# A change to a kernel

A Trainium2 kernel in raw Bass. Each change is traced through the code before it is run; then its result is given, and at the end why.

## The inputs

From the reference program:

~~~python
D_MODEL = 1024
BATCH = 1
SEQ = 1024
DEPTH = 1
CHUNK = 64
D_RNN = 1280
N_LRU_BLOCKS = 16
LRU_BLOCK = D_RNN // N_LRU_BLOCKS
CONV_WIDTH = 4
LRU_C = 8.0
N_HEADS = 16
N_KV_HEADS = 4
HEAD_DIM = 64
Q_GROUP = N_HEADS // N_KV_HEADS
WINDOW = 128
WINDOW_CHUNKS = WINDOW // CHUNK
D_ATTN = N_HEADS * HEAD_DIM
D_KV = N_KV_HEADS * HEAD_DIM
D_FF = ((-(-8 * D_MODEL // 3)) + 255) // 256 * 256
RMS_EPS = 1e-6
IN_SPLITS = [D_RNN, D_RNN, D_ATTN, D_KV, D_KV, D_MODEL, D_MODEL]
D_IN = sum(IN_SPLITS)
kernel_name = "hybrid_rglru_swa_sink_alibi_sandwich"
_drawn_inputs = setup_inputs
def setup_inputs(seed: int = 0) -> dict:
    key = jax.random.key(seed)
    ks = jax.random.split(key, 24)
    f32 = jnp.float32
    L = DEPTH
    def nrm(k, shape, fan_in):
        return jax.random.normal(k, shape, f32) * (fan_in ** -0.5)
    def gain(k, shape):
        return 1.0 + 0.05 * jax.random.normal(k, shape, f32)
    u = jax.random.uniform(ks[9], (L, D_RNN), f32, 0.9, 0.999)
    a0 = u ** (1.0 / LRU_C)
    lru_lambda = jnp.log(a0) - jnp.log1p(-a0)
    return {
        "x": jax.random.normal(ks[0], (BATCH, SEQ, D_MODEL), f32),
        "norm_pre_mix": gain(ks[1], (L, D_MODEL)),
        "w_in": nrm(ks[2], (L, D_MODEL, D_IN), D_MODEL),
        "conv_w": nrm(ks[3], (L, CONV_WIDTH, D_RNN), CONV_WIDTH),
        "conv_b": 0.02 * jax.random.normal(ks[4], (L, D_RNN), f32),
        "w_rg": nrm(ks[5], (L, N_LRU_BLOCKS, LRU_BLOCK, LRU_BLOCK), LRU_BLOCK),
        "b_rg": 0.02 * jax.random.normal(ks[6], (L, D_RNN), f32),
        "w_ig": nrm(ks[7], (L, N_LRU_BLOCKS, LRU_BLOCK, LRU_BLOCK), LRU_BLOCK),
        "b_ig": 0.02 * jax.random.normal(ks[8], (L, D_RNN), f32),
        "lru_lambda": lru_lambda,
        "attn_sinks": 0.5 * jax.random.normal(ks[10], (L, N_HEADS), f32),
        "w_lru_br": nrm(ks[11], (L, D_RNN, D_MODEL), D_RNN),
        "w_attn_br": nrm(ks[12], (L, D_ATTN, D_MODEL), D_ATTN),
        "b_gate": 0.02 * jax.random.normal(ks[13], (L, 2 * D_MODEL), f32),
        "w_out": nrm(ks[14], (L, D_MODEL, D_MODEL), D_MODEL),
        "norm_post_mix": gain(ks[15], (L, D_MODEL)),
        "norm_pre_ffn": gain(ks[16], (L, D_MODEL)),
        "w_ffn_gate": nrm(ks[17], (L, D_MODEL, D_FF), D_MODEL),
        "w_ffn_up": nrm(ks[18], (L, D_MODEL, D_FF), D_MODEL),
        "w_ffn_down": nrm(ks[19], (L, D_FF, D_MODEL), D_FF),
        "norm_post_ffn": gain(ks[20], (L, D_MODEL)),
    }
def setup_inputs(seed=0):
    import zlib
    import numpy as np
    out = dict(_drawn_inputs(seed))
    spreads = {}
    factors = {'b_rg': 8.0, 'b_ig': 8.0, 'b_gate': 8.0}
    for name, (base, spread) in spreads.items():
        noise = np.random.default_rng([zlib.crc32(name.encode()), seed]).standard_normal(out[name].shape)
        drawn = base * np.exp(spread * noise) if base else spread * noise
        out[name] = __import__('jax').numpy.asarray(drawn.astype(out[name].dtype))
    for name, factor in factors.items():
        out[name] = (out[name] * factor).astype(out[name].dtype)
    return out
~~~

## The kernel

This version passes the check below. Parts that the changes do not touch are left out, as marked.

~~~python
from contextlib import ExitStack
import numpy as np
import concourse.bass as bass
from concourse import mybir
F32 = mybir.dt.float32
F32R = mybir.dt.float32r
ACT = mybir.ActivationFunctionType
ALU = mybir.AluOpType
AX_X = mybir.AxisListType.X
P = 128
D = 1024
KD = D // P
SEQ = 1024
T = 512
HALVES = SEQ // T
# ... lines 16 to 26 left out
D_FF = 2816
KF = D_FF // P
EPS = 1e-6
LRU_C = 8.0
MASKED = -1e30
RING = 4
CAP = 4 * P
# ... lines 34 to 43 left out
DOWN = [4, 4, 4, 4, 3, 3]
# ... lines 45 to 52 left out
BASE = []
# ... lines 54 to 57 left out
N_MIX = _n
# ... lines 59 to 61 left out
N_UP = 7 * KF
DOWN_BLOCKS = len(DOWN) * KD
# ... lines 64 to 78 left out
def op_slot(n):
    return (n - N_MIX + 2) % RING
# ... lines 81 to 88 left out
N_DOWN = [N_MIX + N_UP + DOWN_BLOCKS * _h for _h in range(HALVES)]
assert (N_UP + 2) % RING == 0 and DOWN_BLOCKS % RING == 0 and EARLY % 2
assert later_base(EARLY) == early_base(EARLY) and later_base(KF) == N_DOWN[0]
PARAMS = {}
_at = 0
for _name, _w in [("g_pre_mix", KD), ("g_post_mix", KD), ("g_pre_ffn", KD), ("g_post_ffn", KD),
                  ("conv_w", TAPS * KR), ("conv_b", KR), ("lam", KR), ("sink", 8),
                  ("b_rg", KR), ("b_ig", KR), ("b_gate_lru", KD), ("b_gate_attn", KD)]:
    PARAMS[_name] = _at
    _at += _w
N_PARAMS = _at
# ... lines 100 to 105 stand in the diff
        cursor = [0]
        def at(name, shape, dt, offset=None):
            size = 4 * int(np.prod(shape[1:]))
            size = (size + 31) // 32 * 32
            if offset is None:
                offset = cursor[0]
                cursor[0] += size
            return nc.alloc_sbuf_tensor_at(name, shape, dt, offset=offset + sbuf0)
        def sem(name):
            return ctx.enter_context(nc.semaphore(name))
        sbuf0 = (nc.sbuf_base + 31) // 32 * 32
        w_raw = at("w_raw", [P, RING, CAP], F32)
        w_hi = at("w_hi", [P, RING, CAP], F32R)
        w_lo = at("w_lo", [P, RING, CAP], F32R)
# ... lines 120 to 123 left out
        ones = at("ones", [P, P], F32)
        ones_r = at("ones_r", [P, P], F32R)
        eye = at("eye", [P, P], F32)
# ... lines 127 to 130 left out
        dev = at("dev", [P, T // P], F32)
        stat = at("stat", [P, 6, 8], F32)
        acc = at("acc", [P, T], F32)
        acc_lo = at("acc_lo", [P, T], F32R, cursor[0])
        sq = at("sq", [P, T], F32)
        acc_hi_a = at("acc_hi_a", [P, T], F32R, cursor[0])
        rstd_a = at("rstd_a", [P, T], F32)
        acc_hi_b = at("acc_hi_b", [P, T], F32R, cursor[0])
        rstd_b = at("rstd_b", [P, T], F32)
# ... lines 140 to 146 left out
        h_hi = at("h_hi", [P, KD, T], F32R)
        x1_all = at("x1_all", [P, KD, T], F32, reg_h)
        h_lo = at("h_lo", [P, KD, T], F32R)
        rows = at("rows", [P, KD, T], F32)
# ... lines 151 to 188 left out
        f0_low = KF - KD
# ... lines 190 to 199 left out
        f1 = at("f1", [P, 3 * KD, T], F32R, reg_b + 2 * quad)
        f1_f = at("f1_f", [P, 3 * KD, T], F32, reg_b + 2 * quad)
        x1_fin = at("x1_fin", [P, KD, T], F32, reg_b + 5 * quad)
        u4, u2, u3, c22 = rstd_a[:], rstd_b[:], acc[:], sq[:]
        def f0_tile(t):
            return f0[:, t, :] if t < f0_low else rows[:, t - f0_low, :]
        def f0_lo(t):
            return f0_r[:, t, :] if t < f0_low else rows_r[:, t - f0_low, :]
        def f0_hi(t):
            if t < 2:
                return tmp_r[:, t, :]
            if t < K2:
                return alibi_r[:, t - 2, :]
            if t < KD:
                return h_lo[:, t - K2, :]
# ... lines 215 to 220 stand in the diff
            if t < 4:
                return f1[:, KF + t - 2, :]
            return h_hi[:, t - K2, :] if t < KD else f0_hi(t - KD)
        def early_raw(n):
            i = n - N_MIX
            return w_raw[:, i, :] if i < RING else w_ring[:, RING + i % RING, :]
        def a11_raw(t):
            return xs[:, 0, :] if t % 2 else w_raw[:, 2, :]
        def a12_raw(t):
            return w_ring[:, 0, :] if t == 1 else w_raw[:, 0, :]
        def a21_raw(t):
            return w_ring[:, 1, :] if t == 1 else w_raw[:, 1, :]
        def a22_raw(t):
            return xs[:, 1, :] if t % 2 else w_raw[:, 3, :]
# ... lines 235 to 241 left out
        f1_d = nc.dram_tensor("f1_scratch", (KF, P, T), F32).ap()
        assert sbuf0 + cursor[0] <= nc.sbuf_usable_end, (sbuf0 + cursor[0], nc.sbuf_usable_end)
        ps = ctx.enter_context(nc.psum_tensor("ps", [P, 8, 512], F32))
        BK_STAT = 3
        BK_RSTD = 4
# ... lines 247 to 250 left out
        BK_S, BK_PT, BK_PV = 2, 4, 6
        w_loaded = [sem(f"w_loaded{i}") for i in range(RING)]
# ... lines 253 to 256 left out
        x1_all_loaded = sem("x1_all_loaded")
        alibi_loaded = sem("alibi_loaded")
        xs_loaded = [sem(f"xs_loaded{i}") for i in range(2)]
        x1_stored, out_stored = sem("x1_stored"), sem("out_stored")
        w_hi_made, w_lo_made = sem("w_hi_made"), sem("w_lo_made")
        blocks_done = sem("blocks_done")
        prep_act, prep_dve, zeroed = sem("prep_act"), sem("prep_dve"), sem("zeroed")
        squared, summed, stat_mm, dev_made, rstd_made = (
            sem("squared"), sem("summed"), sem("stat_mm"), sem("dev_made"), sem("rstd_made"))
        acc_hi_made, acc_lo_made = sem("acc_hi_made"), sem("acc_lo_made")
        summed_0 = sem("summed_0")
        diag_made, spread, rstd_copied = sem("diag_made"), sem("spread"), sem("rstd_copied")
# ... lines 269 to 291 left out
        row_out = sem("row_out")
# ... lines 293 to 300 left out
        u2_made, u3_made, c22_made, c21_made, c12_made, sc_made = (
            sem("u2_made"), sem("u3_made"), sem("c22_made"), sem("c21_made"), sem("c12_made"),
            sem("sc_made"))
        f0_made, f1_made, f1_stored = sem("f0_made"), sem("f1_made"), sem("f1_stored")
        f1_loaded = [sem(f"f1_loaded{i}") for i in range(4)]
        h1_made, t1_made, t2_made, t3_made, t4_made, t_hi_made, t_lo_made = (
            sem("h1_made"), sem("t1_made"), sem("t2_made"), sem("t3_made"), sem("t4_made"),
            sem("t_hi_made"), sem("t_lo_made"))
# ... lines 309 to 314 stand in the diff
                eng.wait_ge(s, value)
        def own_wait(eng):
            eng.sem_inc(waits_closed, 1)
        def uc_of(q):
            return ps[:, BK_UC[q], :]
        def col(name, t, n=1):
            return par[:, bass.ds(t + PARAMS[name], n)]
        def half_col(name, t):
# ... lines 323 to 329 left out
        def rd(ap):
            return ap.bitcast(F32)
        def sum_base(n):
            return (KD + 1) * (n - 1)
        def acc_hi_of(n):
            return acc_hi_b if n in (1, 3, 5) else acc_hi_a
        def rstd_of(n):
            return rstd_b if n in (1, 3, 5) else rstd_a
# ... lines 338 to 351 left out
        def _(sp_eng):
            def load(dram, g, sizes, n):
                off = 0
                for b, size in enumerate(sizes):
                    wait_pos(sp_eng, w_lo_made, n + b - RING + 1)
                    sp_eng.dma_start(w_raw[:, b % RING, 0:size * P],
                                     dram[g, :, off:off + size * P]).then_inc(w_loaded[b % RING], 16)
                    off += size * P
            def load_gates(dram, g, sizes, n, i0):
                off, i, half = 0, i0, slice(0, P // 2)
                for b, size in enumerate(sizes):
                    s = b % RING
                    wait_pos(sp_eng, w_lo_made, n + b - RING + 1)
                    if size == 4:
                        sp_eng.dma_start(w_raw[:, s, 0:CAP], dram[g, :, off:off + CAP])\
                            .then_inc(w_loaded[s], 16)
                    elif i in MIXED:
# ... lines 369 to 372 left out
                        sp_eng.dma_start(w_raw[:, s, 0:P], dram[g, :, off + P:off + 2 * P])\
                            .then_inc(w_loaded[s], 16)
                    else:
                        at0 = off + (size - 2) * P
                        sp_eng.dma_start(w_raw[:, s, 0:2 * P], dram[g, :, at0:at0 + 2 * P])\
                            .then_inc(w_loaded[s], 16)
                    off += size * P
                    i += size < 4 and sizes[b - 1] < 4
            def stream(stages, bases):
                for name, sizes, groups in stages:
# ... lines 383 to 385 left out
                    first = 1 if base == 0 else 0
# ... lines 387 to 397 left out
            for t in range(KD):
                sp_eng.dma_start(rows[:, t, :], x_d[0][t]).then_inc(x0_loaded[t], 16)
            sp_eng.dma_start(par[:], par_d).then_inc(par_loaded, 16)
            sp_eng.dma_start(eye[:], eye_d).then_inc(par_loaded, 16)
# ... lines 402 to 404 left out
            def load_early(n, t, q):
                i = n - N_MIX
                if i < RING:
                    sp_eng.wait_ge(w_lo_made, n - RING + 1)
                elif i < 2 * RING:
                    sp_eng.wait_ge(blocks_done, N_MIX)
                else:
                    sp_eng.wait_ge(w_lo_made, n - RING + 1)
# ... lines 413 to 426 left out
            def load_p1(t):
                if t < 2:
                    sp_eng.wait_ge(p1_stored[0], 16 * ((EARLY + 1) // 2))
                    sp_eng.wait_ge(p1_stored[1], 16 * (EARLY // 2))
                else:
                    sp_eng.wait_ge(c11_made, t - 1)
                sp_eng.dma_start(p1_raw(t), p1_d[t]).then_inc(p1_loaded[t % 2], 16)
            load_early(first_op(0), 0, 0)
            for t in range(1, EARLY):
                load_early(first_op(t), t, 0)
                load_early(second_op(t - 1), t - 1, 1)
                if t == 4:
                    sp_eng.wait_ge(w_lo_made, N_MIX + RING)
# ... lines 440 to 443 left out
                if t == 9:
                    load_a21(1)
                    load_a12(1)
                    sp_eng.wait_ge(added, 2 * KD)
# ... lines 448 to 452 left out
            for t in range(2, KF):
                sp_eng.wait_ge(w_lo_made, op_at("a22", t - 2) + 1)
                load_a22(t)
                sp_eng.wait_ge(w_lo_made, op_at("s4", t - 2) + 1)
                load_a11(t)
                sp_eng.wait_ge(s_made, 4 * before(t) + 4)
                if before(t) >= EARLY:
                    sp_eng.wait_ge(w_lo_made, op_at("a12", t - 1) + 1)
                load_a12(t)
                sp_eng.wait_ge(w_lo_made, op_at("s3", before(t)) + 1)
                load_a21(t)
                if t < EARLY:
                    load_p1(t)
            sp_eng.wait_ge(w_lo_made, N_DOWN[0])
# ... lines 467 to 472 stand in the diff
            nc.gpsimd.memset(u_carry[:], 0.0).then_inc(zeroed, 1)
            nc.gpsimd.memset(h_carry[:], 0.0).then_inc(zeroed, 1)
            nc.gpsimd.memset(rd(k_hi[:, :, 0:CH]), 0.0).then_inc(zeroed, 1)
            nc.gpsimd.memset(rd(k_lo[:, :, 0:CH]), 0.0).then_inc(zeroed, 1)
            nc.gpsimd.memset(rd(v_hl[0:CH, 0, :, :]), 0.0).then_inc(zeroed, 1)
            def split(sizes, n, turn):
                for b, size in enumerate(sizes):
                    s, w = b % RING, slice(0, size * P)
                    pool.wait_ge(w_loaded[s], (turn + b // RING + 1) * 16)
                    wait_pos(pool, blocks_done, n + b - RING + 1)
                    own_wait(pool)
                    nc.gpsimd.tensor_scalar(w_hi[:, s, w], w_raw[:, s, w], 1.0, 0.0,
                                            ALU.mult, ALU.add).then_inc(w_hi_made, 1)
                    pool.wait_ge(w_hi_made, n + b + 1)
                    nc.gpsimd.tensor_tensor(w_lo[:, s, w], w_raw[:, s, w], rd(w_hi[:, s, w]),
                                            ALU.subtract).then_inc(w_lo_made, 1)
            used = [0] * RING
            def split_gates(sizes, n, i0):
                i = i0
                for b, size in enumerate(sizes):
                    s, w = b % RING, slice(0, (4 if size == 4 else 2) * P)
                    pool.wait_ge(w_loaded[s], (n // RING + b // RING + 1) * 16)
                    if size < 4 and i in MIXED:
# ... lines 496 to 498 left out
                    nc.gpsimd.tensor_scalar(w_hi[:, s, w], w_raw[:, s, w], 1.0, 0.0,
                                            ALU.mult, ALU.add).then_inc(w_hi_made, 1)
                    pool.wait_ge(w_hi_made, n + b + 1)
                    nc.gpsimd.tensor_tensor(w_lo[:, s, w], w_raw[:, s, w], rd(w_hi[:, s, w]),
                                            ALU.subtract).then_inc(w_lo_made, 1)
                    i += size < 4 and sizes[b - 1] < 4
            def stream(stages, bases):
                for name, sizes, groups in stages:
# ... lines 507 to 509 left out
                    first = 1 if base == 0 else 0
# ... lines 511 to 525 left out
            def split_up(n, src):
                s = op_slot(n)
                pool.wait_ge(blocks_done, n - 1 if n < N_MIX + 2 else n - RING + 1)
                nc.gpsimd.tensor_scalar(w_hi[:, s, :], src, 1.0, 0.0, ALU.mult, ALU.add)\
                    .then_inc(w_hi_made, 1)
                pool.wait_ge(w_hi_made, n + 1)
                nc.gpsimd.tensor_tensor(w_lo[:, s, :], src, rd(w_hi[:, s, :]), ALU.subtract)\
                    .then_inc(w_lo_made, 1)
# ... lines 534 to 565 left out
            for t in range(EARLY, KF):
                pool.wait_ge(*a11_there(t))
                split_up(op_at("a11", t), a11_raw(t))
                split_sum("s2", t, 2, s2_raw(t))
                pool.wait_ge(*a12_there(t))
                split_up(op_at("a12", t), a12_raw(t))
                split_sum("s3", t, 3, a21_raw(t))
                split_sum("s1", t, 1, s1_raw(t))
# ... lines 574 to 591 stand in the diff
            def project(bank, n, slot, sizes, hi, lo, ready=None, tiles=None, inner=None,
                        inner_at=0):
                total, k = sum(sizes), 0
                out = ps[:, bank, :] if isinstance(bank, int) else ps[:, bass.ds(bank, 1), :]
                for b, size in enumerate(sizes):
                    pe.wait_ge(w_lo_made, n + b + 1)
                    s = (slot + b) % RING
                    for q in range(size):
                        if ready:
                            pe.wait_ge(ready[0], ready[1] + k + 1)
                        w = slice(q * P, (q + 1) * P)
                        kk = tiles[k] if tiles else k
                        if hi is q_hi:
                            x_hi, x_lo = q_tile(hi, kk // 2, kk % 2), q_tile(lo, kk // 2, kk % 2)
                        elif isinstance(kk, int):
                            x_hi, x_lo = hi[:, kk, :], lo[:, kk, :]
                        else:
                            x_hi, x_lo = hi[:, bass.ds(kk, 1), :], lo[:, bass.ds(kk, 1), :]
                        mm(out, w_hi[:, s, w], x_hi, start=(k == 0), stop=False)
                        mm(out, w_hi[:, s, w], x_lo, start=False, stop=False)
                        last = mm(out, w_lo[:, s, w], x_hi, start=False,
                                  stop=(k == total - 1))
                        k += 1
                    last.then_inc(blocks_done, 1)
                    if inner and b == inner_at:
                        inner()
            def narrow_sum(part, start, stop):
                for m in range(T // P):
                    last = mm(ps[:, m, 0:2], part[:, m * P:(m + 1) * P], ones[:, 0:2],
                              start=start, stop=stop)
                if stop:
                    last.then_inc(stat_mm, 1)
            def spread_rstd(done):
                pe.wait_ge(diag_made, done)
                mm(ps[:, BK_RSTD, :], ones[:], rstd_a[:], start=True, stop=True).then_inc(spread, 1)
            def stat_sum(n):
                pe.wait_ge(acc_hi_made, n + 1)
                pe.wait_ge(acc_lo_made, n)
                wait_pos(pe, dev_made, n)
                wait_pos(pe, biased, NCH * min((n + 1) // 2, HALVES))
                mm(ps[:, BK_STAT, :], ones_r[:], acc_hi_of(n)[:], start=True, stop=False)
                mm(ps[:, BK_STAT, :], ones_r[:], acc_lo[:], start=False, stop=True).then_inc(stat_mm, 1)
            def gates(h, j, n, slot):
# ... lines 635 to 642 left out
                for g in range(2):
                    s, out = (slot + g) % RING, ps[:, 4 + g, :]
                    pe.wait_ge(w_lo_made, n + g + 1)
                    for k in range(2):
# ... lines 647 to 655 left out
                        last = mm(out, w_lo[:, s, w], x_hi, start=False, stop=(k == 1))
                    last.then_inc(blocks_done, 1)
            def head(h, j, ready):
                n = BASE[h]["head"] + 4 * j
                wait_pos(pe, row_out, 2 * (BK_Y[j] + 1) * h)
                for b in range(2):
                    for u, bank in enumerate((BK_U[j], BK_Y[j])):
                        pe.wait_ge(w_lo_made, n + 2 * b + u + 1)
                        for q in range(4):
# ... lines 665 to 670 left out
                            last = mm(ps[:, bank, :], w_lo[:, s, w], h_hi[:, k, :], start=False,
                                      stop=(k == KD - 1))
                        last.then_inc(blocks_done, 1)
            def recurrent(h):
# ... lines 675 to 678 left out
                for j in range(2, KR):
                    n, slot = 6 * (j - 2) + BASE[h]["step"], 6 * (j - 2)
# ... lines 681 to 685 left out
            def kvq(h):
                n, n_v, n_q = BASE[h]["tail"], BASE[h]["v"], BASE[h]["q"]
                wait_pos(pe, row_out, 2 * KD * h)
# ... lines 689 to 698 left out
                for b in range(4):
                    pe.wait_ge(w_lo_made, n_v + b + 1)
                    for m in range(4):
                        out = ps[:, BK_V[m], 0:D_KV]
                        for q in range(2):
# ... lines 704 to 708 left out
                            last = mm(out, h_hi[:, k, t], w_lo[:, b, w], start=False, stop=(k == KD - 1))
# ... lines 710 to 720 left out
            def scores(h, c):
# ... lines 722 to 726 left out
                for p in range(PAIRS):
                    for b in range(2):
# ... lines 729 to 732 left out
                        last = mm(out, q_lo[:, t, cq], kd_hi[:, p, :, :], start=False, stop=True)
                last.then_inc(qk_done, 1)
            def turn_probs(h, c):
# ... lines 736 to 738 left out
                for i in range(8):
                    last = nc.tensor.transpose(ps[:, BK_PT + i // 4, (i % 4) * P:(i % 4 + 1) * P],
                                               prob[:, i, :], eye[:])
                last.then_inc(pt_done, 1)
            def weigh_values(h, c):
# ... lines 744 to 746 left out
                for half in range(2):
                    for p in range(PAIRS):
# ... lines 749 to 752 left out
                        last = mm(out, v, pt_lo[:, t, :], start=False, stop=True)
# ... lines 754 to 807 left out
            def product(n, slot, x, first, bank):
                pe.wait_ge(w_lo_made, n + 1)
                x_hi, x_lo = x
                for q in range(K2):
# ... lines 812 to 814 left out
                    last = mm(ps[:, bank, :], w_lo[:, slot, w], x_hi[:, k, :], start=False,
                              stop=(q == K2 - 1))
                last.then_inc(blocks_done, 1)
            h0 = (h_hi, h_lo)
            x_t1, x_t2, x_t3, x_t4, x_b22 = [(x[:, 0], x[:, 1]) for x in (t1, t2, t3, t4, b22)]
            def early(n, first):
                i = n - N_MIX
                if i < 3:
                    pe.wait_ge(row_out, 2 * (KD + i + 1))
# ... lines 824 to 852 left out
            def seven(t, parity, slot):
                n, bank = later_base(t), 4 * (parity % 2)
# ... lines 855 to 884 left out
            def down_tile(t, n, slot, hi, lo, ready):
                out = ps[:, t, :] if isinstance(t, int) else ps[:, bass.ds(t, 1), :]
                k = 0
                for b, size in enumerate(DOWN):
                    pe.wait_ge(w_lo_made, n + b + 1)
                    s = (slot + b) % RING
                    for q in range(size):
                        if ready is not None:
                            pe.wait_ge(f_lo_made, ready + k + 1)
                        w = slice(q * P, (q + 1) * P)
                        mm(out, w_hi[:, s, w], hi(k), start=(k == 0), stop=False)
                        mm(out, w_hi[:, s, w], lo(k), start=False, stop=False)
                        last = mm(out, w_lo[:, s, w], hi(k), start=False, stop=(k == KF - 1))
                        k += 1
                    last.then_inc(blocks_done, 1)
            def ffn_down(h):
                n, size = N_DOWN[h], len(DOWN)
                if h == 0:
                    pe.wait_ge(c12_made, KF - 1)
                    hi, lo = f0_hi, f0_lo
                else:
                    pe.wait_ge(row_out, 2 * (2 * KD + 1))
                    hi, lo = f1_hi, lambda k: f1[:, k, :]
                down_tile(0, n, 0, hi, lo, KF * h)
                if h == 0:
                    pe.wait_ge(c12_made, KF)
                else:
                    pe.wait_ge(row_out, 2 * 3 * KD)
                    stat_sum(6)
# ... lines 914 to 923 stand in the diff
            pe.wait_ge(summed_0, KD - 1)
            narrow_sum(acc, True, True)
            spread_rstd(1)
            for h in range(HALVES):
                recurrent(h)
                kvq(h)
                pe.wait_ge(par_loaded, 32)
                attention(h)
                attn_branch(h)
                out_tiles(BASE[h]["o"], UNIT, mg_hi, mg_lo, (gb_made, KD * (h + 1)),
                          (attn_part, KD * (h + 1)), (mg_lo_made, KD * h, 2 + 2 * h))
# ... lines 935 to 946 stand in the diff
            def load_xs(s, t, src):
                act.dma_start(xs[:, t % 2, :], src[t]).then_inc(xs_loaded[t % 2], 16)
            def deviation(n):
                act.wait_ge(stat_mm, n + 1)
                fn(rstd_of(n)[:], ps[:, BK_STAT, :], ACT.Sqrt, bias=eps_ap, scale=1.0 / D)\
                    .then_inc(dev_made, 1)
            def acc_hi(n):
                act.wait_ge(summed, sum_base(n + 1))
                fn(acc_hi_of(n)[:], acc[:], ACT.Copy).then_inc(acc_hi_made, 1)
            def narrow_deviation(n):
                act.wait_ge(stat_mm, n + 1)
                fn(dev.rearrange("p (m o) -> p m o", o=1), ps[:, 0:4, 0:1], ACT.Sqrt, bias=eps_ap,
                   scale=1.0 / D).then_inc(dev_made, 1)
            def square(n, t, src):
                wait_pos(act, summed, t + (sum_base(n) + 1))
                fn(sq[:], src, ACT.Square).then_inc(squared, 1)
            def norm_hi(k, t):
                act.wait_ge(normed, KD * k + t + 1)
                fn(h_hi[:, t, :], h_raw(k, t), ACT.Copy).then_inc(h_hi_made, 1)
            def conv_in(h, j, done, q, bank=0):
# ... lines 967 to 970 left out
                fn(u_raw[:, 0:TAPS - 1], u_carry[:, bass.ds(j, 1), :], ACT.Copy).then_inc(u_ctx, 1)
                fn(u_raw[:, TAPS - 1:], ps[:, bank, :], ACT.Copy).then_inc(u_copied, 1)
# ... lines 973 to 976 left out
                act.wait_ge(u_copied, J * 2 + (2 if bank == BK_UC[q] else 1))
                own_wait(act)
                fn(uc_of(q), u_raw[:, 0:T], ACT.Identity, bias=col("conv_b", j),
                   scale=col("conv_w", j)).then_inc(tap0, 1)
            def conv_hi(h, j, q):
                act.wait_ge(taps, (j + KR * h) * 3 + 3)
                fn(uc_hi[:, q, :], uc_of(q), ACT.Copy).then_inc(uc_hi_made, 1)
# ... lines 984 to 990 left out
            def gate_fns(h, j, n):
# ... lines 992 to 1000 left out
                fn(g_a[:], g_r[:], ACT.Exp, bias=sp[:, 0, bass.ds(j, 1)],
                   scale=sp[:, 0, bass.ds(j, 1)]).then_inc(exp_made, 1)
                fn(g_r[:], g_r[:], ACT.Tanh, bias=sp2[:, bass.ds(j, 1)],
                   scale=sp2[:, bass.ds(j, 1)]).then_inc(th_made, 1)
            def gate_root(h, j):
                J = j + KR * h
                act.wait_ge(th_made, J + 1)
                fn(g_s[:], g_r[:], ACT.Sqrt).then_inc(root_made, 1)
            def gelu(h, j, done, q, bank=2):
                J = j + KR * h
                act.wait_ge(blocks_done, done)
                fn(gy[:, q, :], ps[:, bank, :], ACT.Gelu_apprx_tanh).then_inc(gelu_made, 1)
            def decay(h, j):
                act.wait_ge(amp_made, j + KR * h + 1)
                act.wait_ge(loss_made, j + KR * h + 1)
                fn(g_a[:], g_r[:], ACT.Identity, bias=one_ap, scale=-1.0).then_inc(a_made, 1)
            def lru_out_hi(h, j):
                act.wait_ge(lru_made, j + KR * h + 1)
                own_wait(act)
                fn(lru_hi[:, bass.ds(j, 1), :], g_h[:], ACT.Copy).then_inc(lru_hi_made, 1)
            def recurrent(h):
# ... lines 1022 to 1029 left out
                else:
# ... lines 1031 to 1033 left out
                    fn(sp[:, 1, :], sp[:, 0, :], ACT.Exp, scale=-1.0).then_inc(prep_act, 1)
# ... lines 1035 to 1107 left out
            def attention(h):
# ... lines 1109 to 1114 left out
                def gate(c, C):
# ... lines 1116 to 1118 left out
                    fn(xs[:, 0, :], ps[:, 0, :], ACT.Tanh, bias=half_col("b_gate_lru", c),
                       scale=0.5).then_inc(ga_made, 1)
# ... lines 1121 to 1152 left out
            def attn_branch(h):
                def tile(c, C):
# ... lines 1155 to 1158 left out
                    fn(tmp[:, 0, :], ps[:, 0, :], ACT.Tanh, bias=half_col("b_gate_attn", c),
                       scale=0.5).then_inc(gb_made, 1)
# ... lines 1161 to 1168 left out
            def row_tile(n, t, done, to=rows):
                act.wait_ge(blocks_done, done)
                bank = ps[:, bass.ds(t, 1), :]
# ... lines 1172 to 1206 left out
            one_ap, eps_ap = 1.0, EPS
# ... lines 1208 to 1263 left out
            def t_hi(made, x, raw, k):
                act.wait_ge(made, k + 1)
                fn(x[:, 0, k, :], raw[:, 1, k, :], ACT.Copy).then_inc(t_hi_made, 1)
            def f0_split(t):
                act.wait_ge(f0_made, t + 1)
                fn(f0_hi(t), f0_tile(t), ACT.Copy).then_inc(f_hi_made, 1)
            def f1_split(t):
                act.wait_ge(f1_loaded[t // 6], 16)
                if t >= KD:
                    act.wait_ge(blocks_done, N_DOWN[1] - len(DOWN) + (t - KD) // 4 + 1)
                fn(f1_hi(t), f1_f[:, t, :], ACT.Copy).then_inc(f_hi_made, 1)
# ... lines 1275 to 1305 left out
            for k in range(K2):
                act.wait_ge(h1_made, k + 1)
                fn(b22[:, 0, k, :], rows[:, K2 + k, :], ACT.Copy).then_inc(t_hi_made, 1)
# ... lines 1309 to 1320 left out
            act.wait_ge(w_lo_made, op_at("s3", 1) + 1)
# ... lines 1322 to 1344 left out
            for k in range(2 * KD, KF - 1):
                f0_split(k)
            gate_1(t)
            f0_split(KF - 1)
            f1_out(t)
            act.wait_ge(blocks_done, N_DOWN[0])
            act.wait_ge(f1_stored, 16 * KF)
            for i in range(4):
                lo, up = 6 * i, min(6 * i + 6, KF)
                act.dma_start(f1_f[:, lo:up, :], f1_d[lo:up].rearrange("k p t -> p k t"))\
                    .then_inc(f1_loaded[i], 16)
            row_tile(6, 0, N_DOWN[0] + len(DOWN), rows0)
            row_tile(6, 1, N_DOWN[0] + 2 * len(DOWN), rows0)
            for t in range(KD):
                f1_split(t)
            with act.Fori(2, KD - 1) as t:
                row_tile(6, t, t * len(DOWN) + (N_DOWN[0] + len(DOWN)), rows0)
            for t in range(KD, KF):
                f1_split(t)
            row_tile(6, KD - 1, N_DOWN[1], rows0)
            acc_hi(6)
            act.wait_ge(blocks_done, N_DOWN[1])
            act.wait_ge(x1_stored, 2 * 16 * KD)
            for t in range(KD):
                act.dma_start(x1_fin[:, t, :], x1_d[1][t]).then_inc(x1_all_loaded, 16)
# ... lines 1370 to 1376 stand in the diff
                        act.wait_ge(added, 2 * KD + c + 1)
# ... lines 1378 to 1393 stand in the diff
            def open_sum(n):
                wait_pos(dve, stat_mm, n)
                wait_pos(dve, summed, sum_base(n))
                nc.vector.memset(acc[:], 0.0).then_inc(summed, 1)
            def split_acc(n):
                dve.wait_ge(acc_hi_made, n + 1)
                dve.wait_ge(summed, sum_base(n + 1))
                tt(acc_lo[:], acc[:], rd(acc_hi_of(n)[:]), ALU.subtract).then_inc(acc_lo_made, 1)
            def add_square(n, t, sem_value):
                dve.wait_ge(*sem_value)
                dve.wait_ge(summed, t + (sum_base(n) + 1))
                tt(acc[:], acc[:], sq[:], ALU.add).then_inc(summed, 1)
            def invert(n):
                dve.wait_ge(dev_made, n + 1)
                nc.vector.reciprocal(rstd_of(n)[:], rstd_of(n)[:]).then_inc(rstd_made, 1)
            def normalise(k, gain, rstd, src, loaded):
                for t in range(KD):
# ... lines 1411 to 1413 left out
                    stt(h_raw(k, t), src(t), col(gain, t), rstd, ALU.mult, ALU.mult)\
# ... lines 1415 to 1425 left out
            def conv(h, j, q):
                J = j + KR * h
                dve.wait_ge(tap0, J + 1)
                for k in range(1, TAPS):
                    if k > 1:
                        dve.wait_ge(taps, J * 3 + (k - 1))
                    stt(uc_of(q), u_raw[:, k:k + T], col("conv_w", j + KR * k), uc_of(q),
                        ALU.mult, ALU.add).then_inc(taps, 1)
# ... lines 1434 to 1438 left out
            def recurrence(h, j, q):
                J = j + KR * h
                dve.wait_ge(i_made, J + 1)
                stt(uc_of(q), g_i[:], 1.0, uc_of(q), ALU.add, ALU.mult).then_inc(iu_made, 1)
                dve.wait_ge(exp_made, J + 1)
                dve.wait_ge(root_made, J + 1)
                stt(g_r[:], g_a[:], 1.0, g_r[:], ALU.add, ALU.mult).then_inc(loss_made, 1)
                stt(g_s[:], g_a[:], 1.0, g_s[:], ALU.add, ALU.mult).then_inc(amp_made, 1)
                dve.wait_ge(amp_made, J + 1)
                dve.wait_ge(iu_made, J + 1)
                stt(uc_of(q), g_s[:], 0.5, uc_of(q), ALU.mult, ALU.mult).then_inc(b_made, 1)
                dve.wait_ge(b_made, J + 1)
                dve.wait_ge(a_made, J + 1)
                nc.vector.tensor_tensor_scan(g_h[:], g_a[:], uc_of(q), h_carry[:, bass.ds(j, 1)],
                                             ALU.mult, ALU.add).then_inc(scanned, 1)
# ... lines 1454 to 1458 left out
                tt(g_h[:], g_h[:], gy[:, q, :], ALU.mult).then_inc(lru_made, 1)
# ... lines 1460 to 1465 left out
            def recurrent(h):
# ... lines 1467 to 1469 left out
                if h:
                    invert(2)
                    dve.wait_ge(rstd_made, 3)
# ... lines 1473 to 1475 left out
                for kd in (kd_hi, kd_lo):
                    for half in range(2):
                        r = slice(64 * half, 64 * half + 64)
                        nc.vector.memset(rd(kd[r, :, 1 - half, :]), 0.0).then_inc(kd_zeroed, 1)
# ... lines 1480 to 1492 left out
            def kvq(h):
                if h:
                    dve.wait_ge(pv_done, NCH)
                    nc.vector.tensor_copy(k_lo[:, :, 0:CH], rd(k_lo[:, :, T:T + CH])).then_inc(kept_lo, 1)
# ... lines 1497 to 1648 left out
            def narrow_invert(n):
                dve.wait_ge(dev_made, n + 1)
                nc.vector.reciprocal(dev[:], dev[:]).then_inc(rstd_made, 1)
                dve.wait_ge(rstd_made, n + 1)
                tt(rstd_a.rearrange("p (m t) -> p m t", t=P),
                   dev.rearrange("p (m o) -> p m o", o=1).broadcast_to([P, T // P, P]),
                   eye.rearrange("p (o t) -> p o t", o=1).broadcast_to([P, T // P, P]), ALU.mult)\
                    .then_inc(diag_made, 1)
# ... lines 1657 to 1695 left out
            def up_bank(t, name):
                if t < 2:
                    bank = t * 4 + ["s4", "s3", "s1", "s2"].index(name) if name != "a22" else 1 - t
                elif t < EARLY:
                    i = {"s2": 0, "s1": 1, "s3": 2, "a22": 3, "s4": 0}[name]
                    bank = (2, 3, 1, 0)[i] if t == 2 else t % 2 * 4 + i
                else:
                    bank = t % 2 * 4 + {"s2": 1, "a12": 2, "s3": 3, "s1": 1, "a22": 0, "s4": 2}[name]
# ... lines 1704 to 1789 left out
            for k in range(K2):
                dve.wait_ge(h1_made, K2 + k + 1)
                tt(t3_f[:, 1, k, :], rows[:, K2 + k, :], rows[:, k, :], ALU.subtract).then_inc(t3_made, 1)
# ... lines 1793 to 1795 left out
            for k in range(K2):
                tt(t1_f[:, 1, k, :], rows[:, k, :], t1_f[:, 0, k, :], ALU.subtract).then_inc(t1_made, 1)
# ... lines 1798 to 1857 left out
            for k in range(KD + 4, KF - 1):
                f0_split(k)
            take_f1(t)
            f0_split(KF - 1)
            open_sum(6)
            for t in range(2):
                add_square(6, t, (row_out, 2 * (2 * KD + t) + 1))
            for t in range(KD):
                f1_split(t)
            with dve.Fori(2, KD - 1) as t:
                add_square(6, t, (row_out, t * 2 + (4 * KD + 1)))
            for t in range(KD, KF):
                f1_split(t)
            add_square(6, KD - 1, (row_out, 2 * (3 * KD - 1) + 1))
            split_acc(6)
            invert(6)
            open_sum(7)
            dve.wait_ge(rstd_made, 7)
            for t in range(KD - 1):
                for c in (2 * t, 2 * t + 1):
# ... lines 1878 to 1890 stand in the diff
    return k_tiles(w[:, c * P:(c + 1) * P]).reshape(P, -1)
def weight_streams(w_in, w_rg, w_ig, w_lru_br, w_attn_br, w_out, w_gate, w_up, w_down):
    bounds = np.cumsum([0, D_RNN, D_RNN, HEADS * HD, D_KV, D_KV, D, D])
    u, y, q, k, v, gl, ga = [w_in[:, bounds[i]:bounds[i + 1]] for i in range(7)]
    order = [(2 * p + half) * GRP + a for p in range(PAIRS) for a in range(GRP) for half in range(2)]
    q = q.reshape(D, HEADS, HD)[:, order].reshape(D, -1)
    w_attn_br = w_attn_br.reshape(HEADS, HD, D)[order].reshape(-1, D)
    def gate(w, j):
# ... lines 1899 to 1901 left out
        first, last = (1, 3) if j == 0 else (0, 2) if j in (4, 9) else (0, 3)
        part = full[(j + first) * P:(j + last) * P, j * P:(j + 1) * P]
        return k_tiles(part).reshape(P, -1)
    def cat(*parts):
        return np.concatenate(parts, axis=1)
    return {
        "head": np.stack([cat(*[cols(m, j)[:, b * CAP:(b + 1) * CAP] for b in range(2) for m in (u, y)])
                          for j in range(2)]),
        "step": np.stack([cat(*[x for jj in range(j, j + 4)
                                for x in (cols(u, jj), gate(w_rg, jj - 2), gate(w_ig, jj - 2), cols(y, jj))])
                          for j in range(2, KR, 4)]),
        "tail": cat(cols(k, 0), gate(w_rg, 8), gate(w_ig, 8),
                    cols(k, 1), gate(w_rg, 9), gate(w_ig, 9))[None],
        "v": k_tiles(v).reshape(P, -1)[None],
        "q": np.stack([cat(cols(q, t), cols(q, t + 1)) for t in range(0, KD, 2)]),
        "a": np.stack([cat(cols(gl, c), cols(w_lru_br, c)) for c in range(KD)]),
        "b": np.stack([cat(cols(ga, c), cols(w_attn_br, c)) for c in range(KD)]),
# ... lines 1919 to 1968 left out
~~~

## The check

Each version is built for the chip and then run in the instruction-level simulator with its race detector on. The run must end, and the outputs must be finite and agree with the reference within bounds. A version can fail by a data race, a semaphore race, a deadlock, NaN or inf, wrong values, a read of memory that it has not written, or a refusal by the build. The simulator fills memory that was never written with NaN and refuses most reads of bytes that still belong to an earlier tile. The race detector takes semaphore waits and drains, with what follows from them, as order. Queue order serves between TensorE's matmuls and transposes, except in the row-tile case below; on another engine it does not order a compute instruction's write after an earlier compute instruction's read, whatever the distance. It also counts as data races, when nothing orders them, two engines on one PSUM bank and 32-partition quadrant, reads included; two matmuls from different row tiles of one tiling mode into one bank and quadrant; and two Pool instructions in which different Q7 cores both read or both write the same 16 partitions, the cores being counted from each operand's start partition. A wait on an engine's compute instruction covers its earlier compute instructions. Most reads of SBUF or PSUM bytes last written under another tensor's name are refused, padding included.

## Change 1, to the kernel above

~~~diff
--- before.py
+++ after.py
@@ -100,6 +100,7 @@
 WARM_UP = 24
 PREP_STEPS = 17
 DVE_LAST = 5
+HALF = [slice(0, T // 2), slice(T // 2, T)]
 HALVED = PARAMS["b_rg"]
 def build(nc, x_d, par_d, alibi_d, eye_d, w_d, x1_d, out_d):
     with ExitStack() as ctx:
@@ -215,6 +216,10 @@
             if t < 2 * KD:
                 return t2_flat[:, t - KD, :]
             return h_hi[:, t - 2 * KD + K2, :] if t < 2 * KD + K2 else h_lo[:, t - 2 * KD, :]
+        def last_w(b, s, w):
+            if b < RING:
+                return w_hi[:, s, w], w_lo[:, s, w]
+            return h_hi[:, b, w], h_hi[:, b + 2, w]
         def f1_hi(t):
             if t < 2:
                 return h_lo[:, t + 6, :]
@@ -309,6 +314,7 @@
         f_hi_made, f_lo_made = sem("f_hi_made"), sem("f_lo_made")
         scaled, added = sem("scaled"), sem("added")
         pool_scaled, pool_added = sem("pool_scaled"), sem("pool_added")
+        last_done, last_out = sem("last_done"), sem("last_out")
         waits_closed = sem("waits_closed")
         def wait_pos(eng, s, value):
             if not isinstance(value, int) or value > 0:
@@ -467,6 +473,16 @@
             for h in range(HALVES):
                 with sp_eng.Fori(0, KD // 2) as g:
                     load(w_d["d"], g, DOWN * 2, g * (2 * len(DOWN)) + N_DOWN[h])
+            def out_half(x, t):
+                if t < DVE_LAST:
+                    sp_eng.wait_ge(added, 3 * KD + DVE_LAST * x + t + 1)
+                else:
+                    sp_eng.wait_ge(pool_added, (KD - DVE_LAST) * x + t - DVE_LAST + 1)
+                sp_eng.dma_start(out_d[1][t][:, HALF[x]], rows[:, t, HALF[x]]).then_inc(out_stored, 16)
+            for t in (0, 5, 1, 2, 6, 3, 4, 7):
+                out_half(0, t)
+            for t in range(DVE_LAST):
+                out_half(1, t)
         @block.gpsimd
         def _(pool):
             nc.gpsimd.memset(ones[:], 1.0).then_inc(zeroed, 1)
@@ -574,18 +590,33 @@
                 split_a22(t)
                 split_sum("s4", t, 4, a11_raw(t))
             for h in range(HALVES):
-                with pool.Fori(0, KD // 2) as g:
+                with pool.Fori(0, KD // 2 - h) as g:
                     split(DOWN * 2, g * (2 * len(DOWN)) + N_DOWN[h],
                           g * 3 + (N_MIX + DOWN_BLOCKS * h) // RING)
-            pool.wait_ge(rstd_copied, 1)
-            pool.wait_ge(row_out, 2 * KD * 4)
-            for i, t in enumerate(range(DVE_LAST, KD)):
-                nc.gpsimd.tensor_tensor(rows[:, t, :], rows[:, t, :], rstd_b[:], ALU.mult)\
-                    .then_inc(pool_scaled, 1)
-                pool.wait_ge(x1_all_loaded, 16 * KD)
-                pool.wait_ge(pool_scaled, i + 1)
-                nc.gpsimd.tensor_tensor(rows[:, t, :], rows[:, t, :], x1_fin[:, t, :], ALU.add)\
-                    .then_inc(pool_added, 1)
+            n = N_DOWN[1] + len(DOWN) * (KD - 2)
+            turn = (N_MIX + DOWN_BLOCKS) // RING + 9
+            split(DOWN + DOWN[:4], n, turn)
+            for b in range(4, len(DOWN)):
+                at_n = n + len(DOWN) + b
+                s, w = (len(DOWN) + b) % RING, slice(0, DOWN[b] * P)
+                hi, lo = last_w(b, s, w)
+                pool.wait_ge(w_loaded[s], (turn + (len(DOWN) + b) // RING + 1) * 16)
+                nc.gpsimd.tensor_scalar(hi, w_raw[:, s, w], 1.0, 0.0, ALU.mult, ALU.add)\
+                    .then_inc(w_hi_made, 1)
+                pool.wait_ge(w_hi_made, at_n + 1)
+                nc.gpsimd.tensor_tensor(lo, w_raw[:, s, w], rd(hi), ALU.subtract).then_inc(w_lo_made, 1)
+            pool.wait_ge(x1_all_loaded, 16 * KD)
+            pool.wait_ge(row_out, 2 * (KD * 4 - 1))
+            for x in range(2):
+                pool.wait_ge(rstd_copied, x + 1)
+                pool.wait_ge(last_out, 2 * x + 2)
+                for i, t in enumerate(range(DVE_LAST, KD)):
+                    row = rows[:, t, HALF[x]]
+                    nc.gpsimd.tensor_tensor(row, row, rstd_b[:, HALF[x]], ALU.mult)\
+                        .then_inc(pool_scaled, 1)
+                    pool.wait_ge(pool_scaled, (KD - DVE_LAST) * x + i + 1)
+                    nc.gpsimd.tensor_tensor(row, row, x1_fin[:, t, HALF[x]], ALU.add)\
+                        .then_inc(pool_added, 1)
         @block.tensor
         def _(pe):
             mm = nc.tensor.matmul
@@ -914,10 +945,46 @@
                 down_tile(1, n + size, size, hi, lo, None)
                 if h:
                     pe.wait_ge(dev_made, 7)
-                with pe.Fori(1, KD // 2) as it:
+                with pe.Fori(1, KD // 2 - h) as it:
                     for q in range(2):
                         t = it * 2 + q
                         down_tile(t, t * size + n, size * q, hi, lo, None)
+                if h:
+                    down_tile(KD - 2, n + size * (KD - 2), 0, hi, lo, None)
+                    down_last(n + size * (KD - 1), size)
+            def last_half(x, n, slot, after_block):
+                out, k, cols = ps[:, 7 - x, 0:T // 2], 0, HALF[x]
+                for b, size in enumerate(DOWN):
+                    if x == 0:
+                        pe.wait_ge(w_lo_made, n + b + 1)
+                    for q in range(size):
+                        hi_w, lo_w = last_w(b, (slot + b) % RING, slice(q * P, (q + 1) * P))
+                        mm(out, hi_w, f1_hi(k)[:, cols], start=(k == 0), stop=False)
+                        mm(out, hi_w, f1[:, k, cols], start=False, stop=False)
+                        last = mm(out, lo_w, f1_hi(k)[:, cols], start=False, stop=(k == KF - 1))
+                        k += 1
+                    if b in after_block:
+                        after_block[b]()
+                last.then_inc(last_done, 1)
+            def half_sum(x):
+                for part, first in ((acc, True), (sq, False)):
+                    for m in range(2 * x, 2 * x + 2):
+                        last = mm(ps[:, m, 0:2], part[:, m * P:(m + 1) * P], ones[:, 0:2],
+                                  start=first, stop=not first)
+                    if first:
+                        pe.wait_ge(last_out, 2 * x + 1)
+                last.then_inc(stat_mm, 1)
+            def half_spread(x):
+                pe.wait_ge(diag_made, x + 2)
+                mm(ps[:, BK_RSTD + x, 0:T // 2], ones[:], rstd_a[:, HALF[x]], start=True, stop=True)\
+                    .then_inc(spread, 1)
+            def down_last(n, slot):
+                last_half(0, n, slot, {})
+                pe.wait_ge(row_out, 2 * (4 * KD - 1))
+                pe.wait_ge(summed, sum_base(8) - 1)
+                last_half(1, n, slot, {0: lambda: half_sum(0), 2: lambda: half_spread(0)})
+                half_sum(1)
+                half_spread(1)
             pe.wait_ge(zeroed, 6)
             with pe.Fori(0, WARM_UP) as _:
                 mm(ps[:, 7, 0:P], ones[:], ones[:], start=True, stop=True)
@@ -935,12 +1002,6 @@
             ffn_up()
             for h in range(HALVES):
                 ffn_down(h)
-            pe.wait_ge(summed, sum_base(8) - 1)
-            pe.wait_ge(row_out, 2 * KD * 4 - 2)
-            narrow_sum(acc, True, False)
-            pe.wait_ge(row_out, 2 * KD * 4 - 1)
-            narrow_sum(sq, False, True)
-            spread_rstd(2)
         @block.scalar
         def _(act):
             fn = nc.scalar.activation
@@ -1370,7 +1431,7 @@
             for c in range(2):
                 load_xs(0, c, x1_d[0])
             deviation(6)
-            for t in range(KD):
+            for t in range(KD - 1):
                 row_tile(7, t, N_DOWN[1] + len(DOWN) * (t + 1))
                 for c in (2 * t, 2 * t + 1):
                     if c < KD:
@@ -1378,16 +1439,22 @@
                         act.dma_start(out_d[0][c], rows0[:, c, :]).then_inc(out_stored, 16)
                         if c + 2 < KD:
                             load_xs(0, c + 2, x1_d[0])
-            narrow_deviation(7)
-            act.wait_ge(spread, 2)
-            fn(rstd_b[:], ps[:, BK_RSTD, :], ACT.Copy).then_inc(rstd_copied, 1)
-            for t in (0, 5, 1, 2, 6, 3, 4, 7):
-                if t < DVE_LAST:
-                    act.wait_ge(added, 3 * KD + t + 1)
-                else:
-                    act.wait_ge(pool_added, t - DVE_LAST + 1)
-                act.dma_start(out_d[1][t], rows[:, t, :]).then_inc(out_stored, 16)
-            act.wait_ge(out_stored, HALVES * 16 * KD)
+            act.wait_ge(summed, sum_base(8) - 1)
+            for x in range(2):
+                bank = ps[:, 7 - x, 0:T // 2]
+                act.wait_ge(last_done, x + 1)
+                fn(sq[:, HALF[x]], bank, ACT.Square).then_inc(last_out, 1)
+                fn(rows[:, KD - 1, HALF[x]], bank, ACT.Copy, scale=col("g_post_ffn", KD - 1))\
+                    .then_inc(last_out, 1)
+                act.wait_ge(stat_mm, 8 + x)
+                fn(dev[:, 2 * x:2 * x + 2].rearrange("p (m o) -> p m o", o=1),
+                   ps[:, 2 * x:2 * x + 2, 0:1], ACT.Sqrt, bias=eps_ap, scale=1.0 / D).then_inc(dev_made, 1)
+                act.wait_ge(spread, x + 2)
+                fn(rstd_b[:, HALF[x]], ps[:, BK_RSTD + x, 0:T // 2], ACT.Copy).then_inc(rstd_copied, 1)
+            for i, t in enumerate(range(DVE_LAST, KD)):
+                act.wait_ge(pool_added, KD - DVE_LAST + i + 1)
+                act.dma_start(out_d[1][t][:, HALF[1]], rows[:, t, HALF[1]]).then_inc(out_stored, 16)
+            act.wait_ge(out_stored, (HALVES + 1) * 16 * KD)
         @block.vector
         def _(dve):
             tt, ts, stt = nc.vector.tensor_tensor, nc.vector.tensor_scalar, nc.vector.scalar_tensor_tensor
@@ -1878,13 +1945,33 @@
                     if c < KD:
                         add_norm(6, "g_post_ffn", 2 * KD, 5, c // 2, c % 2, rows0)
                 add_square(7, t, (row_out, 2 * (3 * KD + t) + 1))
-            narrow_invert(7)
-            dve.wait_ge(rstd_copied, 1)
-            for t in range(DVE_LAST):
-                tt(rows[:, t, :], rows[:, t, :], rstd_b[:], ALU.mult).then_inc(scaled, 1)
-                dve.wait_ge(x1_all_loaded, 16 * KD)
-                dve.wait_ge(scaled, 3 * KD + t + 1)
-                tt(rows[:, t, :], rows[:, t, :], x1_fin[:, t, :], ALU.add).then_inc(added, 1)
+            def half_invert(x):
+                dve.wait_ge(dev_made, 8 + x)
+                m = slice(2 * x, 2 * x + 2)
+                nc.vector.reciprocal(dev[:, m], dev[:, m]).then_inc(rstd_made, 1)
+                dve.wait_ge(rstd_made, 8 + x)
+                tt(rstd_a[:, HALF[x]].rearrange("p (m t) -> p m t", t=P),
+                   dev[:, m].rearrange("p (m o) -> p m o", o=1).broadcast_to([P, 2, P]),
+                   eye.rearrange("p (o t) -> p o t", o=1).broadcast_to([P, 2, P]), ALU.mult)\
+                    .then_inc(diag_made, 1)
+            def scale_half(x, t):
+                tt(ps[:, t % 2, 0:T // 2], rows[:, t, HALF[x]], ps[:, BK_RSTD + x, 0:T // 2], ALU.mult)\
+                    .then_inc(scaled, 1)
+            def add_half(x, t):
+                dve.wait_ge(scaled, 3 * KD + DVE_LAST * x + t + 1)
+                tt(rows[:, t, HALF[x]], ps[:, t % 2, 0:T // 2], x1_fin[:, t, HALF[x]], ALU.add)\
+                    .then_inc(added, 1)
+            dve.wait_ge(x1_all_loaded, 16 * KD)
+            for x in range(2):
+                half_invert(x)
+                dve.wait_ge(spread, x + 2)
+                scale_half(x, 0)
+                for t in range(1, DVE_LAST):
+                    if t > 1 or x:
+                        dve.wait_ge(added, 3 * KD + DVE_LAST * x + t - 1)
+                    scale_half(x, t)
+                    add_half(x, t - 1)
+                add_half(x, DVE_LAST - 1)
 def k_tiles(w):
     return w.reshape(-1, P, w.shape[1]).transpose(1, 0, 2)
 def cols(w, c):
~~~

### Trace

1. Hunks in order.
 - `HALF`: two 256-column slices.
 - `last_w`: for block b≥4 the weights come from `h_hi` tiles b and b+2 instead of `w_hi`/`w_lo`.
 - New semaphores `last_done`, `last_out`.
 - SP: eight first-half and five second-half output DMAs.
 - Pool: one loop trip fewer in half 1, ten explicit blocks, two blocks split into `h_hi`, then scale and add by halves.
 - PE: the last tile becomes two 256-column passes in banks 7 and 6, with `half_sum` (banks 0 to 3) and `half_spread` (banks 4 and 5). The old tail is removed.
 - ACT: `row_tile(7, t)` for seven tiles, then a two-trip loop over banks 7/6, 0 to 3 and 4/5.
 - DVE: `half_invert`, `scale_half` into banks 0/1 reading banks 4/5, and `add_half`.

2. Weight stream. `n = N_DOWN[1] + 36`, the base SP uses at g=3. `turn = (N_MIX + 48)//4 + 9`, the old expression at h=1, g=3. Blocks 0 to 9 go through `split`; block 9 waits for `blocks_done` n+6, and tile 6 (`down_tile(KD - 2, ...)`) supplies exactly six. For b=4, `at_n = n+10`, s=10%4=2; for b=5, n+11, s=3. `w_loaded` is awaited at turn+3, the third load of that slot in the group. PE slots for the last tile are (6+b)%4 = 2, 3, 0, 1 for b=0..3, matching `split`. Nobody now waits on `blocks_done` from the last tile. Counts agree.

3. Is `h_hi[:, 4:8]` free? The tail of `f0_hi` maps t=16..19 to `h_hi` 4..7, so half 0 reads them. `f1_hi` uses `h_lo` 6 and 7, `f1` 22 and 23, `h_hi` 0..3 for t=4..7, then `f0_hi(0..13)`, which touches tmp, alibi, `h_lo` 0..3 and `t2_flat`. Half 1 therefore never reads `h_hi` 4..7. Pool writes them after a wait at `blocks_done` n+6, far beyond N_DOWN[1], so the half 0 readers are finished. `rows0` is filled while half 0 still reads `h_hi` 4..7, so it cannot lie there. PE waits for `w_lo_made` n+11 and n+12 before reading. This reuse holds under the same name.

4. Last tile on PE. `last_half(0)` writes bank 7; its former reader, `row_tile(6, 7)`, is covered by `row_out` 2*3*KD = 48. `last_half(1)` writes bank 6 after `row_out` ≥ 62, which is the end of `row_tile(7, 6)`. `summed` ≥ 62: `open_sum(7)` makes 55 and seven `add_square` calls make 62. Those waits also free banks 0 to 5 for the sums and spreads. The f32r operand `f1_hi(k)[:, cols]` is 256 wide, and the output `ps[:, 7 - x, 0:T // 2]` is within one bank.

5. Statistic chain, x=0. ACT waits for `summed` 62, then `last_done` 1, squares bank 7 into `sq[:, 0:256]` (`last_out` 1), and copies to rows (2). PE, after block 0, sums `acc`, waits for `last_out` 1, sums `sq`, and `stat_mm` goes 7→8. ACT then takes `dev_made` to 8. DVE takes the reciprocal, `rstd_made` 8, and writes the diagonal, `diag_made` 2. PE after block 2 waits for `diag_made` 2, writes bank 4, and `spread` becomes 2. For x=1 the numbers are 9, 9, 9, 3, 3. No cycle: each wait is fed by an earlier instruction of another queue. The DVE write of `rstd_a` after its `add_norm` reads is ordered by `summed` 62 through ACT to `dev_made` 8.

6. Who touches bank 4 after `spread` reaches 2? On ACT:
`act.wait_ge(spread, x + 2)` then `fn(rstd_b[:, HALF[x]], ps[:, BK_RSTD + x, 0:T // 2], ACT.Copy).then_inc(rstd_copied, 1)`.
On DVE: `dve.wait_ge(spread, x + 2)` then `scale_half(x, 0)`, whose second input is `ps[:, BK_RSTD + x, 0:T // 2]`.
Both are released by the same increment, and both read bank 4 on all 128 partitions. Does anything order the two? The old DVE code had `dve.wait_ge(rstd_copied, 1)`; that line is removed, and only Pool waits on `rstd_copied` now. In the other direction, ACT in trip 0 waits on no `scaled` or `added` value before its copy. DVE then runs four further `scale_half(0, t)`; t≥2 waits only on DVE's own `added`. The Trainium skill's PSUM page says ACT and DVE on the same bank and quadrant raise a collision even when both only read, and that such readers mostly get wrong data. The check counts this as a data race.

7. Does trip 1 repeat it? ACT copies bank 5 after `spread` 3 and DVE reads bank 5 after `spread` 3, with no edge between them. The same fault appears again.

8. Other accesses. `scale_half` writes banks 0/1: ACT read them for `dev` before `dev_made` 8, and PE's `half_sum(1)` stays in banks 2 and 3. Reuse of bank 0 at t=2 waits for `added` 25, so `add_half(0)` has read it. Between halves, `add_half(0, 4)` reads bank 0 and `scale_half(1, 0)` writes it; the `rstd_made` 9 wait on a later DVE instruction covers the former. Each `tensor_tensor` has one PSUM input, with fp32 output, which is legal. Pool reads only SBUF (`rstd_b`, `x1_fin`), so it stays off PSUM.

9. Output counts. Half 0 gives 8 stores, half 1 gives 8+5 from SP and 3 from ACT: 24*16 = 384 = `(HALVES + 1) * 16 * KD`. SP's `added` values run to 24+10 and `pool_added` to 6, all reached.

10. Weighing. Indices, counts, the `h_hi` reuse and the handshakes close. One fault stands: ACT's copy to `rstd_b` and DVE's `scale_half` read the same PSUM bank, released by one semaphore value with no order between them. It is present on every schedule as an unordered pair, and nothing earlier in the run fails on the printed lines. The forecast is a data race reported on bank 4.

Verdict before the run: it fails with a data race (chance of passing: 6 in 100).

### Result

The version failed with a data race.

~~~text
PsumBankConflict: PSUM bank conflict (core 0): Activation READ(ps) and the earlier DVE READ(ps) both use PSUM bank 4, partitions 0-31, and nothing orders them: the earlier instruction is DVE instruction #1140 and engine Activation is only synchronized with DVE instructions through #1138.
Prior Instruction I-15287 : DVE TensorTensor out=[dt.float32@ps_set+512:[[4096, 128], [1, 256]]] in=[dt.float32@rows_78_set+512:[[4096, 128], [1, 256]], dt.float32@ps_set+2048:[[4096, 128], [1, 256]]] op=AluOpType.mult  update:S[scaled]++1
Current Instruction I-12665 : ACT Activation wait:S[spread]>=2 out=[dt.float32@rstd_b_70_set:[[512, 128], [1, 256]]] in=[dt.float32@ps_set+2048:[[4096, 128], [1, 256]], 0, 1, 0] func=ActivationFunctionType.Copy  update:S[rstd_copied]++1
~~~

## Trying a fix

Steps 6 and 7 already found this fault. The message's Activation, `I-12665`, waits `S[spread]>=2` and reads bank 4; `I-15287`, DVE #1140, reads it too, with ACT synchronized only through #1138. DVE must wait on `rstd_copied`, in both trips.

~~~diff
--- before.py
+++ after.py
@@ -1965,5 +1965,5 @@
             for x in range(2):
                 half_invert(x)
-                dve.wait_ge(spread, x + 2)
+                dve.wait_ge(rstd_copied, x + 1)
                 scale_half(x, 0)
                 for t in range(1, DVE_LAST):
~~~

ACT's copy waits for `spread` and increments `rstd_copied`, so the new wait orders DVE's reads of banks 4 and 5 after both PE's write and ACT's read. ACT's copy waits on nothing that DVE does after this point, so no cycle arises: the copies give 1 and 2, as Pool already expects. The remaining risk is a second fault in the halved tail or the `h_hi` reuse that the first report hid; the printed lines show none. Chance of passing: 88 in 100.

The patched version passed the check.

The pass confirms that `rstd_copied` 1 and 2 order the reads of banks 4 and 5, without a deadlock; the patched version was not run on a chip. It cures the fault and gives up only the overlap of ACT's copy with DVE's multiplies of the same half. "DVE must wait" is too strong: ACT could wait for DVE's reads. "waits on nothing that DVE does after this point" fails for trip 1, whose copy needs `diag_made` 3.

## Why change 1 failed

The rule, in the check's text and in the Trainium skill's PSUM page, is that two engines may not use one PSUM bank and quadrant at once, reads included. Before the change, `dve.wait_ge(rstd_copied, 1)` stood here and DVE multiplied by `rstd_b` from SBUF. A chip would be harmed where the reads overlap: the page measured the collision error and mostly wrong data for ScalarE and VectorE reads.

The trace in hindsight. Step 6 decided it, and the DVE read that the message names is `scale_half(0, 1)`, the first of that step's four further reads. The same pair on bank 5, found in step 7, was never reported by a run; the patched version orders it too. Two overstatements: step 5, "each wait is fed by an earlier instruction of another queue", though DVE's `rstd_made` wait is fed by its own reciprocal; and step 8, "Each `tensor_tensor` has one PSUM input", though the one in `half_invert` has none, its inputs being `dev` and `eye`. Step 3 rests on a left-out value, K2 taken as 4. The counts in steps 2, 4, 5 and 9 recount correctly. The passing run settles for the simulator the doubts over the `h_hi` reuse, the weight stream and the store count.

To carry over. When a change lets a second engine read a PSUM bank directly instead of an SBUF copy, check that a wait orders it against the engine making that copy; two engines' reads of one bank and quadrant, released by one semaphore value with nothing else ordering them, can collide although neither writes.
